# A change to a kernel

A Trainium2 kernel in raw Bass. Each change is traced through the code before it is run; then its result is given, and at the end why.

## The inputs

From the reference program:

~~~python
D_MODEL = 1024
BATCH = 1
SEQ = 1024
DEPTH = 1
DEC_BATCH = 8
DEC_SEQ = 8
PAST_LEN = 4096
PAGE_SIZE = 128
HEAD_DIM = 64
DILATED_GROUPS = ((128, 1), (512, 4), (2048, 16))
N_GROUPS = 3
H_A = 4
H_B = 4
D_A = N_GROUPS * H_A * HEAD_DIM
D_A_OUT = H_A * HEAD_DIM
D_B = H_B * HEAD_DIM
D_FF = 2816
CONV_W = 3
ROPE_THETA = 10000.0
EPS = 1e-6
Q_BLOCK = 128
SB_BIAS_INIT = -8.0
D_IN = 3 * D_A + 3 * D_B + 2 * D_MODEL
SPLITS = (D_A, 2 * D_A, 3 * D_A, 3 * D_A + D_B, 3 * D_A + 2 * D_B, 3 * D_A + 3 * D_B)
kernel_name = "hybrid_dilated_stickbreak_decoder_step"
_drawn_inputs = setup_inputs
def setup_inputs(seed: int = 0) -> dict:
    key = jax.random.key(seed)
    ks = jax.random.split(key, 24)
    f32 = jnp.float32
    def nrm(k, shape, scale):
        return jax.random.normal(k, shape, f32) * scale
    n_pages = PAST_LEN // PAGE_SIZE
    n_used = DEC_BATCH * n_pages
    n_pool = n_used + max(1, n_used // 4)
    perm = jax.random.permutation(ks[0], n_pool)
    page_table = perm[:n_used].reshape(DEC_BATCH, n_pages).astype(jnp.int32)
    win = [min(w, PAST_LEN) for (w, _) in DILATED_GROUPS]
    return {
        "x_prompt": nrm(ks[1], (BATCH, SEQ, D_MODEL), 1.0),
        "x_sample": nrm(ks[2], (DEC_BATCH, DEC_SEQ, D_MODEL), 1.0),
        "cache_kva1": nrm(ks[3], (DEPTH, DEC_BATCH, win[0], 2, H_A, HEAD_DIM), 1.0),
        "cache_kva2": nrm(ks[4], (DEPTH, DEC_BATCH, win[1], 2, H_A, HEAD_DIM), 1.0),
        "cache_kva3": nrm(ks[5], (DEPTH, DEC_BATCH, win[2], 2, H_A, HEAD_DIM), 1.0),
        "cache_kvb": nrm(ks[6], (DEPTH, n_pool, PAGE_SIZE, 2, H_B, HEAD_DIM), 1.0),
        "cache_conv": nrm(ks[7], (DEPTH, DEC_BATCH, CONV_W - 1, 2 * D_FF), 1.0),
        "page_table": page_table,
        "norm1_g": 1.0 + nrm(ks[8], (DEPTH, D_MODEL), 0.02),
        "w_in": nrm(ks[9], (DEPTH, D_MODEL, D_IN), D_MODEL ** -0.5),
        "b_gate": nrm(ks[10], (DEPTH, 2 * D_MODEL), 0.02),
        "w_proj_a": nrm(ks[11], (DEPTH, D_A_OUT, D_MODEL), D_A_OUT ** -0.5),
        "w_proj_b": nrm(ks[12], (DEPTH, D_B, D_MODEL), D_B ** -0.5),
        "w_o": nrm(ks[13], (DEPTH, D_MODEL, D_MODEL), D_MODEL ** -0.5),
        "norm2_g": 1.0 + nrm(ks[14], (DEPTH, D_MODEL), 0.02),
        "w_up": nrm(ks[15], (DEPTH, D_MODEL, 2 * D_FF), D_MODEL ** -0.5),
        "conv_w": nrm(ks[16], (DEPTH, CONV_W, 2 * D_FF), CONV_W ** -0.5),
        "conv_b": nrm(ks[17], (DEPTH, 2 * D_FF), 0.02),
        "w_down": nrm(ks[18], (DEPTH, D_FF, D_MODEL), D_FF ** -0.5),
        "sb_bias": SB_BIAS_INIT + nrm(ks[20], (DEPTH, H_B), 0.1),
        "norm_f_g": 1.0 + nrm(ks[19], (D_MODEL,), 0.02),
    }
def setup_inputs(seed=0):
    import zlib
    import numpy as np
    out = dict(_drawn_inputs(seed))
    spreads = {}
    factors = {'cache_kvb': 25.984,
     'norm1_g': 2.986,
     'b_gate': 8.0,
     'w_proj_b': 26.384,
     'norm2_g': 2.781,
     'conv_b': 3.682,
     'sb_bias': 64.0,
     'norm_f_g': 8.059}
    for name, (base, spread) in spreads.items():
        noise = np.random.default_rng([zlib.crc32(name.encode()), seed]).standard_normal(out[name].shape)
        drawn = base * np.exp(spread * noise) if base else spread * noise
        out[name] = __import__('jax').numpy.asarray(drawn.astype(out[name].dtype))
    for name, factor in factors.items():
        out[name] = (out[name] * factor).astype(out[name].dtype)
    return out
~~~

## The kernel

This version passes the check below. Parts that the changes do not touch are left out, as marked.

~~~python
from contextlib import ExitStack, contextmanager
import concourse.bass as bass
import numpy as np
from concourse import mybir
F32 = mybir.dt.float32
F32R = mybir.dt.float32r
I32 = mybir.dt.int32
ALU = mybir.AluOpType
ACT = mybir.ActivationFunctionType
AX = mybir.AxisListType
ds = bass.ds
P = 128
D = 1024
KD = D // P
SEQ = 1024
QT = SEQ // P
NB = 8
NS = 8
SROWS = NB * NS
ROWS = SEQ + SROWS
RT = QT + 1
HD = 64
# ... lines 23 to 35 left out
SCALE = HD ** -0.5
# ... lines 37 to 51 left out
def shape_constants():
    pos = np.concatenate([np.arange(SEQ), *[np.tile(PAST + np.arange(NS), NB)] * 2]).astype(np.float32)
    half = HD // 2
# ... lines 55 to 65 left out
    for part, (g, residue) in enumerate(((1, group), (2, 2 * group), (2, 2 * group + 1), (0, 0 * group))):
# ... lines 67 to 74 left out
    later = (a[:, None] >= a[None, :]).astype(np.float32)
# ... lines 76 to 82 left out
    after = (same & (group[:, None] > group[None, :])).astype(np.float32)
# ... lines 84 to 99 left out
    def sem(self, name):
        self.sems.append(self.nc.alloc_semaphore(f"{self.stage}_{name}"))
        return self.sems[-1]
# ... lines 103 to 109 left out
def front_stage(nc, K, a, o, hT_hi, hT_lo, zs, gs, copied):
    with stage(nc, "fr") as s:
# ... lines 112 to 128 left out
        zbank = [ps[:, (7 - j) * 512:(8 - j) * 512] for j in range(3)]
# ... lines 130 to 136 left out
        z_ready, rope_parts, rope_done, copy_done = (s.sem(n) for n in ("z_ready", "rope_parts", "rope_done", "copy_done"))
# ... lines 138 to 140 left out
        PLAIN, ROPED, NG = 3, 3, 2 * D // WCH
# ... lines 142 to 285 left out
        def _(dve):
            def variance(t):
                dve.wait_ge(ss_ready, t + 1)
                dve.tensor_scalar(var[:, t:t + 1], ss[:, t:t + 1], 1.0 / D, EPS, ALU.mult, ALU.add).then_inc(var_ready, 1)
            def inverse(t):
# ... lines 291 to 298 left out
                dve.tensor_scalar(t1[:, c], t2[:, c], -0.5, 1.5, ALU.mult, ALU.add).then_inc(chain, 1)
# ... lines 300 to 308 left out
            def h_rest(t):
                n, u = rows_of(t), t % 2
                dve.wait_ge(h_hi_done, t + 1)
                dve.tensor_tensor(hT_lo[:, :, t * P:t * P + n],
                                  tp[:, u * D:(u + 1) * D].rearrange("p (k r) -> p k r", k=KD)[:, :, 0:n],
                                  hT_hi[:, :, t * P:t * P + n].bitcast(F32), ALU.subtract).then_inc(h_lo_done, 1)
            def first_rest(i):
                dve.wait_ge(hi_done, i + 1)
                dve.tensor_tensor(w_lo[:, 0, 2 * i:2 * i + 2, :], raw[:, 0, 2 * i:2 * i + 2, :],
                                  w_hi[:, 0, 2 * i:2 * i + 2, :].bitcast(F32), ALU.subtract).then_inc(lo_done, 1)
            def rest(p):
                dve.wait_ge(hi_done, p + 4)
                dve.tensor_tensor(w_lo[:, p % 2, :, :], raw[:, p % 2, :, :], w_hi[:, p % 2, :, :].bitcast(F32),
                                  ALU.subtract).then_inc(lo_done, 1)
            def heads(ap, c):
                return ap[:, 0:c].rearrange("p (h d) -> p h d", d=HD)
            def rotate(p, t):
                half, i = HD // 2, (p - PLAIN) * RT + t
# ... lines 327 to 330 left out
                dve.wait_ge(z_ready, p * RT + t + 1)
                dve.tensor_tensor(a0, z, cos, ALU.mult).then_inc(rope_parts, 1)
                dve.tensor_tensor(b0[:, :, 0:half], z[:, :, half:HD], sin[:, :, 0:half], ALU.mult).then_inc(rope_parts, 1)
                dve.tensor_tensor(b0[:, :, half:HD], z[:, :, 0:half], sin[:, :, half:HD], ALU.mult).then_inc(rope_parts, 1)
                dve.wait_ge(z_stored[t % 3], stored(p, t))
                dve.wait_ge(rope_parts, 3 * i + 3)
                dve.tensor_tensor(zt[:, t % 3, 0:c], ra[:, 0:c], rb[:, 0:c], ALU.add).then_inc(rope_done, 1)
# ... lines 338 to 372 left out
        def _(pe):
# ... lines 374 to 382 left out
            def project(p, t):
# ... lines 384 to 392 left out
                if t == QT:
# ... lines 394 to 399 left out
                    last.then_inc(z_ready, 1)
# ... lines 401 to 411 left out
                last.then_inc(z_ready, 1)
# ... lines 413 to 448 left out
def copy_new_rows(eng, o, zs, copied):
    n = 0
    for g, w in enumerate(WINDOWS):
        w = min(w, SEQ)
        for part, c0 in enumerate((KA + 256 * g, VA + 256 * g)):
            cols = slice(part * 256, part * 256 + 256)
            eng.dma_start(o[f"p{g + 1}"][:, cols], zs[SEQ - w:SEQ, c0:c0 + 256]).then_inc(copied, 16)
# ... lines 456 to 469 left out
def prompt_dilated_stage(nc, K, a, zs, ls, oTd):
    with stage(nc, "pd") as s:
# ... lines 472 to 475 left out
        UNITS = [(g, t) for g in range(3) for t in range(QT)]
        H, N = len(UNITS), 2 * len(UNITS)
# ... lines 478 to 484 left out
        top, total, least = s.sb("top", [P, 3 * QT, 2]), s.sb("total", [P, 3 * QT, 2]), s.sb("least", [P, 3 * QT, 2])
        sbank, tbank, obank = s.psum("sbank", 2048), s.psum("tbank", 1024), s.psum("obank", 1024)
        q_in, k_in = [s.sem(f"q_in{i}") for i in range(4)], [s.sem(f"k_in{i}") for i in range(4)]
        v_in = [s.sem(f"v_in{i}") for i in range(2)]
        mask_in, turned, moved, s_ready, s_done, nm_done, exp_done, scaled = (s.sem(n) for n in (
# ... lines 490 to 544 left out
        def _(act):
            act.preload_act_table_set(EXP_LN)
            def move(e, dst, n):
                act.wait_ge(turned, e + 1)
                act.activation(dst, tbank[:, e % 2 * 512:e % 2 * 512 + n], ACT.Copy).then_inc(moved, 1)
# ... lines 550 to 552 left out
            def exps(n):
                hp, u = n // H, n % H
                g, t = UNITS[u]
                wide = len(near[u]) * P
# ... lines 557 to 567 left out
            def move_probs(n):
                if n >= 3:
                    act.wait_ge(v_done, n - 2)
                wide = at[n % H + 1] - at[n % H]
# ... lines 572 to 589 left out
        def _(dve):
            dve.wait_ge(mask_in, 16)
            def scores(n):
                hp, u = n // H, n % H
                g, t = UNITS[u]
                wide = len(near[u]) * P
# ... lines 596 to 604 left out
                dve.tensor_scalar(nm[:, hp, g, t, :], mx[:, hp, g, t, :], -SCALE, None, ALU.mult).then_inc(nm_done, 1)
            def log_sums(hp, g):
                dve.wait_ge(lden_done, 3 * hp + g + 1)
                dve.tensor_tensor(lse[:, hp, g, :, :], lden[:, hp, g, :, :], nm[:, hp, g, :, :], ALU.subtract).then_inc(lse_done, 1)
            def shares(hp):
# ... lines 610 to 616 left out
                dve.tensor_tensor(x, x, top[:, :, :].unsqueeze(2).to_broadcast([P, 3 * QT, 3, 2]), ALU.subtract).then_inc(tops_done, 1)
                dve.wait_ge(powers_done, hp + 1)
                dve.tensor_tensor(total[:, :, :], x[:, :, 0, :], x[:, :, 1, :], ALU.add).then_inc(chain, 1)
                dve.wait_ge(chain, c + 3)
                dve.tensor_tensor(total[:, :, :], total[:, :, :], x[:, :, 2, :], ALU.add).then_inc(chain, 1)
                dve.wait_ge(chain, c + 4)
                dve.tensor_tensor(total[:, :, :], total[:, :, :], den[:, hp].rearrange("p g t h -> p (g t) h"), ALU.mult).then_inc(chain, 1)
                dve.wait_ge(chain, c + 5)
                dve.reciprocal(least[:, :, :], total[:, :, :]).then_inc(chain, 1)
# ... lines 626 to 630 left out
            def scale(n):
                hp, u = n // H, n % H
                g, t = UNITS[u]
                wide = len(near[u]) * P
# ... lines 635 to 637 left out
            def read_out(hp):
                dve.wait_ge(v_done, (hp + 1) * H)
                for i in range(2):
                    dve.tensor_copy(oT[:, hp, i * 512:i * 512 + 512], obank[:, i * 512:i * 512 + 512]).then_inc(o_done, 1)
# ... lines 642 to 659 left out
        def _(pe):
            def turn_rows(u):
# ... lines 662 to 668 left out
                if u >= 2:
                    pe.wait_ge(moved, u - 1)
# ... lines 671 to 675 left out
            def scores(n):
# ... lines 677 to 679 left out
                pe.wait_ge(moved, u + 1)
                if n >= 2:
                    pe.wait_ge(s_done, 2 * n - 2)
                for h in range(2):
                    part, bank = slice(h * HD, h * HD + HD), (n % 2 * 2 + h) * 512
                    last = pe.matmul(sbank[:, bank:bank + len(keys) * P], qk[part, g, t, hp, :],
                                     qk[part, g, keys[0]:keys[-1] + 1, 2 + hp, :], start=True, stop=True)
                last.then_inc(s_ready, 1)
            def turn_probs(n):
                hp, u, e = n // H, n % H, H + n
                pe.wait_ge(scaled, 2 * n + 2)
                pe.wait_ge(moved, e - 1)
                for j in range(2 * len(near[u])):
                    last = pe.transpose(tbank[:, e % 2 * 512 + j * P:e % 2 * 512 + j * P + P],
                                        pr[:, hp, at[u] + j * P:at[u] + j * P + P], K["ident"][:, :])
                last.then_inc(turned, 1)
            def values(n):
                hp, u = n // H, n % H
                g, t = UNITS[u]
                keys = near[u]
                pe.wait_ge(moved, H + n + 1)
                if n == 0:
                    pe.wait_ge(v_in[0], 6 * 16)
                    pe.wait_ge(v_in[1], 2 * 16)
                if n == H:
                    pe.wait_ge(o_done, 2)
                for j, kt in enumerate(keys):
                    for h in range(2):
                        part, c = slice(h * HD, h * HD + HD), (h * len(keys) + j) * P
                        p = pT[:, n % 3, c:c + P]
                        v = vrow[:, g, kt, (2 * hp + h) * HD:(2 * hp + h) * HD + HD]
                        if g == 0:
                            last = pe.matmul(obank[part, t * P:t * P + P], v, p, start=(t % 4 == 0 and j == 0), stop=False,
                                             skip_group_check=True)
                        elif g == 1:
                            r, half = t // 2, t % 2
                            out = obank[part, half * 512:half * 512 + 512].rearrange("p (i r) -> p r i", r=4)[:, r, :]
                            last = pe.matmul(out, v, p, start=False, stop=False, skip_group_check=True)
                        else:
                            for half in range(2):
                                out = obank[part, half * 512:half * 512 + 512].rearrange(
                                    "p (i t r) -> p t r i", t=QT, r=2)[:, t, :, :]
                                last = pe.matmul(out, v, p.rearrange("p (r i) -> p r i", r=2)[:, :, 32 * half:32 * half + 32],
                                                 start=False, stop=(t == QT - 1), skip_group_check=True)
                last.then_inc(v_done, 1)
# ... lines 725 to 729 left out
            for n in range(H, N + 2 + H + LAG):
                if n < N:
                    scores(n)
                u = n - H - LAG - 1
                if 0 <= u < N:
                    turn_probs(u)
                if u >= 1:
                    values(u - 1)
def prompt_stick_stage(nc, K, G, a, zs, oTd, extra_pool):
    with stage(nc, "ps") as s:
# ... lines 740 to 743 left out
        C, wide = 4 * NS, NB * 4 * NS
        qpad, new_kT, new_sp, new_aw = G["qpad"], G["new_kT"], G["new_sp"], G["new_aw"]
        new_rows = G["kt"][0:SROWS].rearrange("p u x c -> p (u x c)")
        bias4, bias_c = s.sb("bias4", [P, 4]), s.sb("bias_c", [P, C])
        own, own01 = s.sb("own", [SROWS, wide]), s.sb("own01", [SROWS, wide])
        new_z, spread = s.sb("new_z", [SROWS, wide]), s.sb("spread", [SROWS, NB, 4, C])
        new_ex = spread[:, 0:2, :, :].rearrange("p b g c -> p (b g c)")
        bias_z = s.sb("bias_z", [P, 4])
        aT = s.sb("aT", [P, 3, 512])
        zbank, tbank, obank = s.psum("zbank", 2048), s.psum("tbank", 1024), s.psum("obank", 1024)
        row_in = [s.sem(f"row_in{t}") for t in range(QT)]
# ... lines 755 to 783 stand in the diff
        def length(p):
            return (PAIRS[p][0] + 1) * P
        def wave_cols(p, w):
# ... lines 787 to 792 stand in the diff
            if e % 2 == 0:
                eng.activation(dst, src, ACT.Copy).then_inc(page_moved[0], 1)
            else:
                eng.tensor_copy(dst, src).then_inc(page_moved[1], 1)
        @block.sync
        def _(sp):
            sp.dma_start(own_rows[:, 0, :], zs[2 * P:3 * P, QB:ZC]).then_inc(row_in[2], 16)
            sp.dma_start(G["kt"][0:SROWS].rearrange("p u x c -> p (u x c)")[:, 0:ZC], zs[SEQ:ROWS, :]).then_inc(G["rows_in"], 16)
            for t in range(3, QT):
                sp.dma_start(own_rows[:, t - 2, :], zs[t * P:t * P + P, QB:ZC]).then_inc(row_in[t], 16)
# ... lines 803 to 805 left out
            sp.dma_start(G["bias"][:, :], a["stick_bias"]).then_inc(own_in, 16)
            sp.dma_start(bias4[:, :], a["sb_bias"].partition_broadcast(P)).then_inc(own_in, 16)
            sp.dma_start(own[:, :], a["own"][0:SROWS, :]).then_inc(own_in, 16)
            sp.dma_start(own01[:, :], a["own01"][0:SROWS, :]).then_inc(own_in, 16)
            sp.dma_start(G["new_v"][:, :], zs[SEQ:ROWS, VB:VB + 256]).then_inc(own_in, 16)
            load_pages(sp, G, a, (0, 1), 0, 2)
            sp.wait_ge(turned, t_at[LONG, turns[LONG] - 1] + 1)
            load_pages(sp, G, a, (0, 1), 2, 3)
            sp.wait_ge(o_done, N)
            sp.dma_start(oTd[:, 2:4, :], oT[:, :, :]).then_inc(G["o_stored"], 16)
        @block.gpsimd
        def _(pool):
# ... lines 818 to 822 left out
            pool.wait_ge(turned, t_at[LONG, turns[LONG] - 1] + 1)
            load_pages(pool, G, a, (2, 3), 2, 3)
        @block.scalar
        def _(act):
            act.preload_act_table_set(EXP_LN)
            def move_rows(t):
                e = t_at["rows", t]
                act.wait_ge(turned, e + 1)
                act.activation(qk[:, t, :, :].rearrange("p j c -> p (j c)"), tbank[:, e % 2 * 512:e % 2 * 512 + 512],
                               ACT.Copy).then_inc(moved, 1)
# ... lines 833 to 842 stand in the diff
                act.wait_ge(odds_done, n + 1)
                if n >= 4:
                    act.wait_ge(a_done, n - 3)
                act.activation(soft[:, n % 4, 0:L], odds[:, n % 8, 0:L], ACT.Ln, bias=1.0).then_inc(soft_done, 1)
            def leave(n):
                L = length(n // 2)
# ... lines 849 to 870 stand in the diff
                    if it >= 1 and 2 + h < turns[it - 1]:
                        move_weights(it - 1, 2 + h)
# ... lines 873 to 881 stand in the diff
                    move_page(act, 2)
                if it == N:
                    move_page(act, 4)
                    move_page(act, 6)
                for h in range(2):
                    if 0 <= it + 1 < N:
                        soften(2 * it + 2 + h)
        @block.vector
        def _(dve):
            dve.tensor_scalar(bias_z[:, :], K["bias"][:, :], 1.0 / SCALE, None, ALU.mult).then_inc(bias_done, 1)
# ... lines 892 to 929 stand in the diff
                if p >= 4:
                    dve.wait_ge(turned, t_at[p - 4, turns[p - 4] - 1] + 1)
                for w in range(waves[p]):
                    c, i = wave_cols(p, w), w_at[p] + w
                    dve.wait_ge(z_ready, i + 1)
                    for h in range(2):
                        bank = (i % 2 * 2 + h) * 512
                        dve.tensor_scalar(odds[:, (2 * p + h) % 8, c], zbank[:, bank:bank + c.stop - c.start],
                                          bias_z[:, 2 * hp + h:2 * hp + h + 1], Z_MAX / SCALE, ALU.add,
                                          ALU.min).then_inc(z_done, 1)
            def scan(n):
                L = length(n // 2)
                dve.wait_ge(soft_done, n + 1)
                dve.tensor_tensor_scan(out=soft[:, n % 4, 0:L][:, ::-1], data0=soft[:, n % 4, 0:L][:, ::-1],
                                       data1=K["ones"][:, 0:1].to_broadcast([P, L]), initial=0.0,
                                       op0=ALU.add, op1=ALU.mult).then_inc(scanned, 1)
            def weigh(n):
                L = length(n // 2)
                dve.wait_ge(left_done, n + 1)
                dve.tensor_tensor(odds[:, n % 8, 0:L], odds[:, n % 8, 0:L], soft[:, n % 4, 0:L], ALU.mult).then_inc(a_done, 1)
            def read_out(p):
                qt, hp = PAIRS[p]
                dve.wait_ge(o_ready, p + 1)
                dve.tensor_copy(oT[:, hp, qt * P:qt * P + P], obank[:, p % 2 * 512:p % 2 * 512 + P]).then_inc(o_done, 1)
            for it in range(-2, N + 2):
# ... lines 955 to 974 stand in the diff
                    move_page(dve, 3)
                if it == N:
                    move_page(dve, 5)
                    move_page(dve, 7)
        @block.tensor
        def _(pe):
            def turn_rows(t):
                e = t_at["rows", t]
                if t < 2:
# ... lines 984 to 986 left out
                if e >= 2:
                    pe.wait_ge(moved, e - 1)
                for j in range(4):
                    last = pe.transpose(tbank[:, e % 2 * 512 + j * P:e % 2 * 512 + j * P + P],
                                        rows(t)[:, j * P:j * P + P], K["ident"][:, :])
                last.then_inc(turned, 1)
            def scores(p):
                qt, hp = PAIRS[p]
                pe.wait_ge(moved, t_at["rows", qt] + 1)
                for w in range(waves[p]):
                    i, c = w_at[p] + w, wave_cols(p, w)
                    diagonal = w == waves[p] - 1
                    if i >= 2:
                        pe.wait_ge(z_done, 2 * (i - 1))
                    for h in range(2):
                        part, bank = slice(h * HD, h * HD + HD), (i % 2 * 2 + h) * 512
                        last = pe.matmul(zbank[:, bank:bank + c.stop - c.start], qk[part, qt, hp, :],
                                         qk[part, c.start // P:c.stop // P, 2 + hp, :], start=True, stop=not diagonal)
                    if diagonal:
                        for h in range(2):
                            end = (i % 2 * 2 + h) * 512 + c.stop - c.start
# ... lines 1008 to 1035 stand in the diff
                    if e % 2 == 0:
                        pe.wait_ge(G["page_in"][0][e // 2], 64)
                    if e >= 4:
                        pe.wait_ge(page_moved[e % 2], e // 2 - 1)
                    for j in range(4):
                        last = pe.transpose(zbank[:, e % 4 * 512 + j * P:e % 4 * 512 + j * P + P],
                                            page_group(G, 0, e // 2)[:, j, e % 2 * P:e % 2 * P + P], K["ident"][:, :])
                    last.then_inc(page_turned, 1)
            def turn_weights(p, w):
                e = t_at[p, w]
                pe.wait_ge(a_done, 2 * p + 2)
                if e >= 2:
                    pe.wait_ge(moved, e - 1)
                for j in range(turned_blocks(p, w)):
                    for h in range(2):
                        c = e % 2 * 512 + (2 * j + h) * P
                        last = pe.transpose(tbank[:, c:c + P], odds[:, (2 * p + h) % 8, (2 * w + j) * P:(2 * w + j) * P + P],
                                            K["ident"][:, :])
                last.then_inc(turned, 1)
            def values(p, w):
                e, (qt, hp) = t_at[p, w], PAIRS[p]
# ... lines 1057 to 1096 stand in the diff
        return G["pages"][:, u * (PAGES // 2) + 4 * g:u * (PAGES // 2) + 4 * g + n, :]
    half = slice(512, SEQ) if u == 2 else slice(0, 512)
    if g < 2:
        return G["odds"][:, 4 * g:4 * g + n, half]
    if g == 2:
        return G["soft"][:, 0:n, half]
    t = half.start // P
    return G["qk"][:, t:t + n, :, :].rearrange("p t j c -> p t (j c)")
def load_pages(eng, G, a, groups, first, last, consumed=None):
    for k in range(first, last):
# ... lines 1107 to 1109 left out
        for g in groups:
# ... lines 1111 to 1116 left out
            else:
                b = k // 3
                src = (a["cache2"][b].rearrange("(k r) c -> k r c", r=4),
                       a["cache3"][b].rearrange("(k r) c -> k r c", r=16)[:, 0:4, :],
                       a["cache3"][b].rearrange("(k r) c -> k r c", r=16)[:, 4:8, :],
                       a["cache1"][b].unsqueeze(1))[g]
                eng.dma_start(page_group(G, k, g, 4 if g < 3 else 1), src).then_inc(G["page_in"][u][g], 16)
def sample_stage(nc, K, G, a, zs, oTd, early):
    with stage(nc, "sm") as s:
        C = 4 * NS
# ... lines 1127 to 1129 left out
        bias_z, fold = G["bias_z"], s.sb("fold", [P, C])
        after, same = s.sb("after", [P, P]), s.sb("same", [P, P])
        mask = s.sb("mask", [P, 512])
        kt = G["kt"]
# ... lines 1134 to 1137 left out
        top, tops4, parts = s.sb("top", [1, C]), s.sb("tops4", [1, 2, 4, C]), s.sb("parts", [P, C])
        out = s.sb("out", [P, 3, 256])
        oT, oT_a = s.sb("oT", [P, 2, SROWS]), s.sb("oT_a", [P, 2, SROWS])
        qpad, new_kT, new_aw, new_v, total = G["qpad"], G["new_kT"], G["new_aw"], G["new_v"], G["total"]
        vnew = K["lead"][:, :].rearrange("p (b c) -> p b c", b=NB)
        tbank, zbank, abank, small = s.psum("tbank", 2048), s.psum("zbank", 1024), s.psum("abank", 512), s.psum("small", 512)
        obank, carry_sum, top_sum, xbank, maxima_row = small[:, 0:256], small[:, 256:257], small[:, 257:258], small[:, 264:264 + 3 * C], small[0:1, 384:512]
        small_in, vnew_in = s.sem("small_in"), s.sem("vnew_in")
        turned, moved = s.sem("turned"), [s.sem("act_moved"), s.sem("dve_moved")]
        z_ready, z_done, odds_done, soft_done, scanned, left_done, a_done = (s.sem(n) for n in (
            "z_ready", "z_done", "odds_done", "soft_done", "scanned", "left_done", "a_done"))
# ... lines 1149 to 1158 left out
        def landed(k, g):
            return sum(64 if is_stick(i) else 16 for i in range(k % SLOTS, k + 1, SLOTS))
# ... lines 1161 to 1187 left out
        def move(eng, k, e):
# ... lines 1189 to 1191 left out
            eng.wait_ge(z_ready, k)
            dst, src = kt[:, u, e // 2, 0:n], tbank[:, bank:bank + n]
            if u == 0:
                eng.activation(dst, src, ACT.Copy).then_inc(moved[0], 1)
            else:
                eng.tensor_copy(dst, src).then_inc(moved[1], 1)
        @block.scalar
        def _(act):
            act.preload_act_table_set(EXP_LN)
            for k in range(STEPS):
                u, more = k % 2, k + 1 < STEPS
                if is_stick(k):
                    m = stick(k)
                    v = m % 2
                    act.wait_ge(z_done, k + 1)
                    act.activation(odds[:, u, :], odds[:, u, :], ACT.Exp, scale=SCALE).then_inc(odds_done, 1)
# ... lines 1208 to 1240 left out
        def _(dve):
            def exponents(k):
                u = k % 2
                dve.wait_ge(z_ready, k + 1)
                if k >= 2:
                    dve.wait_ge(a_turned, k - 1)
                dve.tensor_scalar(odds[:, u, :], zbank[:, u * 512:u * 512 + 512], bias_z[:, :], Z_MAX / SCALE,
                                  ALU.add, ALU.min).then_inc(z_done, 1)
            def suffix_sums(k):
# ... lines 1250 to 1254 left out
                dve.tensor_tensor_scan(out=suffix[:, v, ::-1], data0=soft[:, v, ::-1],
                                       data1=K["ones"][:, 0:1].to_broadcast([P, 512]), initial=0.0,
                                       op0=ALU.add, op1=ALU.mult).then_inc(scanned, 1)
# ... lines 1258 to 1261 left out
            def carried(k):
# ... lines 1263 to 1266 left out
                dve.scalar_tensor_tensor(out=nbias[:, v:v + 1], in0=carry_sum, scalar=-1.0,
                                         in1=total[:, m // 2:m // 2 + 1], op0=ALU.mult, op1=ALU.subtract).then_inc(nbias_done, 1)
            def maxima(k):
                u, b = k % 2, k // 3
                w = b % 2
                dve.wait_ge(z_ready, k + 1)
# ... lines 1273 to 1277 left out
                dve.tensor_tensor_reduce(out=odds[:, u, :], in0=zbank[:, u * 512:u * 512 + 512], in1=mask[:, :], scale=1.0,
                                         scalar=-3e38, op0=ALU.add, op1=ALU.max, accum_out=mx[:, w:w + 1]).then_inc(z_done, 1)
                dve.wait_ge(z_done, k + 1)
                dve.tensor_scalar(nm[:, w:w + 1], mx[:, w:w + 1], -SCALE, None, ALU.mult).then_inc(nm_done, 1)
            def tops(k):
# ... lines 1283 to 1288 left out
                dve.tensor_copy(tops4[:, b % 2, :, :], top[:, :].unsqueeze(1).to_broadcast([1, 4, C])).then_inc(top_done, 1)
            def peaks(k):
# ... lines 1291 to 1296 left out
                dve.scalar_tensor_tensor(out=peak[:, w:w + 1], in0=top_sum, scalar=-SCALE, in1=nm[:, w:w + 1],
                                         op0=ALU.mult, op1=ALU.subtract).then_inc(peak_done, 1)
            def move_weights(k):
                u = k % 2
                dve.wait_ge(a_turned, k + 1)
                if k >= 2:
                    dve.wait_ge(v_done, k - 1)
                dve.tensor_copy(awT[:, u, :, :].rearrange("p j c -> p (j c)"), abank[:, :]).then_inc(a_moved, 1)
# ... lines 1305 to 1316 left out
            def place(b):
                dve.wait_ge(x_ready, 2 * b + 1)
                for hp in range(2):
                    for h in range(2):
                        part, c = slice(h * HD, h * HD + HD), hp * C + (2 * hp + h) * NS
                        dve.tensor_copy(oT[part, hp, b * NS:b * NS + NS], xbank[part, c:c + NS]).then_inc(x_done, 1)
            def place_shared(b):
                dve.wait_ge(x_ready, 2 * b + 2)
                dve.reciprocal(parts[:, :], xbank[:, 2 * C:3 * C]).then_inc(least_done, 1)
                dve.wait_ge(least_done, b + 1)
                for hp in range(2):
                    for h in range(2):
                        part, c = slice(h * HD, h * HD + HD), (2 * hp + h) * NS
                        dve.tensor_tensor(oT_a[part, hp, b * NS:b * NS + NS], xbank[part, hp * C + c:hp * C + c + NS],
                                          parts[part, c:c + NS], ALU.mult).then_inc(x_done, 1)
# ... lines 1332 to 1369 left out
        def _(pe):
            def turn(k):
                for e in range(8):
# ... lines 1373 to 1376 left out
                    if i >= 4:
                        pe.wait_ge(moved[hp], i // 2 - 1)
# ... lines 1379 to 1382 left out
            def scores(k):
                for hp in range(2):
                    if k:
                        pe.wait_ge(moved[hp], 4 * k)
                if k >= 2:
                    pe.wait_ge(z_done, k - 1)
# ... lines 1389 to 1414 left out
                last.then_inc(z_ready, 1)
# ... lines 1416 to 1425 left out
            def turn_maxima(k):
                b = k // 3
                pe.wait_ge(z_done, k + 1)
# ... lines 1429 to 1437 left out
            def turn_weights(k):
                pe.wait_ge(a_done, k + 1)
                if k:
                    pe.wait_ge(a_moved, k)
                for j in range(4):
                    last = pe.transpose(abank[:, j * P:j * P + P], odds[:, k % 2, j * P:j * P + P], K["ident"][:, :])
                last.then_inc(a_turned, 1)
            def values(k):
                u = k % 2
                if k:
                    pe.wait_ge(o_done, k)
                pe.wait_ge(a_moved, k + 1)
                if is_stick(k):
                    pe.wait_ge(nbias_done, stick(k) + 1)
                else:
                    pe.wait_ge(peak_done, k // 3 + 1)
                def add(g, w, v, first, final, row=0):
                    return pe.matmul(obank[C * g:C * g + C, 0:256], w, v, start=first, stop=final,
                                     tile_position=(row, C * g), skip_group_check=True)
                if is_stick(k):
                    for j in range(4):
                        for g in range(4):
                            last = add(g, awT[:, u, j, C * g:C * g + C], page(k, 4 * g + j)[:, 256:512], j == 0, j == 3)
                else:
                    b = k // 3
                    if b == 0:
                        pe.wait_ge(vnew_in, 48)
                    for j, at in enumerate((lambda g: g, lambda g: 4 + 2 * g, lambda g: 5 + 2 * g)):
                        for g in range(4):
                            add(g, awT[:, u, j, C * g:C * g + C], page(k, at(g))[:, 256:512], j == 0, False)
                    for g in range(4):
                        part = slice(C * g, C * g + C)
                        last = add(g, awT[part, u, 3, part], page(k, 12)[part, 256:512], False, g > 0, C * g)
                        if g == 0:
                            last.then_inc(near_done, 1)
                    pe.wait_ge(near_done, b + 1)
                    last = add(0, awT[C:C + 3 * NS, u, 3, 0:C], vnew[C:C + 3 * NS, b, :], False, True, C)
                last.then_inc(v_done, 1)
# ... lines 1476 to 1512 left out
def tail_stage(nc, K, a, o, zs, gs, early):
    with stage(nc, "tl") as s:
        PAIRS = FT // 2
# ... lines 1516 to 1528 left out
        gate, part, gain, xn, c, dn_raw, dn_lo1 = shared(
# ... lines 1530 to 1544 left out
        before = s.sb("before", [P, 2 * FT, 2 * NB])
# ... lines 1546 to 1551 left out
        zbank = [ps[:, b * 512:b * 512 + 512] for b in (2, 3, 0, 1)]
# ... lines 1553 to 1559 left out
        wo_hi_done, wo_lo_done, z_ready, x_added = (s.sem(n) for n in ("wo_hi_done", "wo_lo_done", "z_ready", "x_added"))
# ... lines 1561 to 1786 left out
        def _(dve):
# ... lines 1788 to 1839 left out
            def convolve(j, i):
                u = ups[:, i * 1536:i * 1536 + 1536]
                t, n = j + i * FT, (j * 2 + i) * TAPS
                news, wide = c[:, i, SEQ:ROWS].rearrange("p (b r) -> p b r", r=NS), ue[:, i, :, :]
# ... lines 1844 to 1878 left out
            def add(i):
# ... lines 1880 to 1942 left out
            def convolve_part(n):
                (c0, c1), bank, t = ROWCHUNKS[n], last_u[n], 2 * FT - 1
                end, base = min(c1, SEQ), (0, 2, 6)[n]
                news, wide = c[:, 1, SEQ:ROWS].rearrange("p (b r) -> p b r", r=NS), ue[:, 1, :, :]
# ... lines 1947 to 2140 left out
def program(nc, a, o, scratch):
    zs, gs, oTd = scratch["zs"], scratch["gs"], scratch["oTd"]
    with ExitStack() as ctx:
        s = Store(nc, ctx, "all")
        K = {}
# ... lines 2146 to 2156 left out
        with ExitStack() as c1:
# ... lines 2158 to 2163 left out
            G = {"pages": s1.sb("pages", [P, PAGES, 512]), "odds": s1.sb("odds", [P, 8, SEQ]), "soft": s1.sb("soft", [P, 4, SEQ]),
                 "qk": s1.sb("qk", [P, QT, 4, P]), "oT": s1.sb("oT", [P, 2, SEQ]), "o_stored": s1.sem("o_stored"),
                 "bias": s1.sb("bias", [P, 1]), "bias_z": s1.sb("bias_z", [P, 1]), "total": s1.sb("total", [P, NB]),
                 "qpad": s1.sb("qpad", [P, 8, NB, 4 * NS]), "new_kT": s1.sb("new_kT", [P, 8, SROWS]),
                 "new_sp": s1.sb("new_sp", [SROWS, NB, 4 * NS]), "new_aw": s1.sb("new_aw", [SROWS, NB, 4 * NS]),
                 "new_v": s1.sb("new_v", [SROWS, 256]),
                 "table": s1.sb("table", [1, NB * PAGES], I32), "table_in": s1.sem("table_in"),
                 "kt": s1.sb("kt", [P, 2, 4, 512]), "rows_in": s1.sem("rows_in"),
# ... lines 2172 to 2229 left out
~~~

## The check

Each version is built for the chip and then run in the instruction-level simulator with its race detector on. The run must end, and the outputs must be finite and agree with the reference within bounds. A version can fail by a data race, a semaphore race, a deadlock, NaN or inf, wrong values, a read of memory that it has not written, or a refusal by the build. The simulator fills memory that was never written with NaN and refuses most reads of bytes that still belong to an earlier tile.

## Change 1, to the kernel above

~~~diff
--- before.py
+++ after.py
@@ -755,29 +755,35 @@
         bias_done, turned, moved, o_ready, o_done = (s.sem(n) for n in ("bias_done", "turned", "moved", "o_ready", "o_done"))
         z_ready, z_done, odds_done, soft_done, scanned, left_done, a_done = (s.sem(n) for n in (
             "z_ready", "z_done", "odds_done", "soft_done", "scanned", "left_done", "a_done"))
-        own_in, rows_turned, zeroed, padded, chain_a, chain_d = (s.sem(n) for n in (
-            "own_in", "rows_turned", "zeroed", "padded", "chain_a", "chain_d"))
-        new_z_ready, c_done, spread_done, sums_ready, sums_taken = (s.sem(n) for n in (
-            "new_z_ready", "c_done", "spread_done", "sums_ready", "sums_taken"))
+        own_in, zeroed, padded, chain_a, chain_d, c_done, spread_done = (s.sem(n) for n in (
+            "own_in", "zeroed", "padded", "chain_a", "chain_d", "c_done", "spread_done"))
         page_turned, page_moved = s.sem("page_turned"), [s.sem("act_page_moved"), s.sem("dve_page_moved")]
-        ORDER = (0, 4, 6, 7, 5, 3, 2, 1)
+        ORDER = (0, 1, 4, 6, 7, 5, 3, 2)
+        TURN_NEW, SCORE_NEW, SUM_NEW = 2, 4, 6
         PAIRS = [(qt, hp) for qt in ORDER for hp in range(2)]
         new_tiles = [range(max(ORDER[:u], default=-1) + 1, qt + 1) for u, qt in enumerate(ORDER)]
         LONG = max(p for p, (qt, _) in enumerate(PAIRS) if qt >= QT // 2)
         N = len(PAIRS)
         waves = [qt // 4 + 1 for qt, _ in PAIRS]
         turns = [qt // 2 + 1 for qt, _ in PAIRS]
-        w_at = [sum(waves[:p]) for p in range(N + 1)]
-        t_at, count = {}, 0
+        w_at = [sum(waves[:p]) + sum(q < p for q in (TURN_NEW, SCORE_NEW, SUM_NEW)) for p in range(N + 1)]
+        t_at, a_at, count = {}, {}, 0
         for it in range(-2, N + 1):
+            for w in range(turns[it - 1] if it >= 1 else 0):
+                if w == 2:
+                    break
+                t_at[it - 1, w] = count
+                count += 1
             if 0 <= it + 2 < N and PAIRS[it + 2][1] == 0:
                 for t in new_tiles[(it + 2) // 2]:
                     t_at["rows", t] = count
                     count += 1
-            if it >= 1:
-                for w in range(turns[it - 1]):
-                    t_at[it - 1, w] = count
-                    count += 1
+            for w in range(2, turns[it - 1] if it >= 1 else 0):
+                t_at[it - 1, w] = count
+                count += 1
+        for p in range(N):
+            for w in range(turns[p]):
+                a_at[p, w] = len(a_at)
         block = s.ctx.enter_context(nc.Block())
         def rows(t):
             return lead[:, t, :] if t < 2 else own_rows[:, t - 2, :]
@@ -787,6 +793,10 @@
             return slice(w * 512, min(length(p), w * 512 + 512))
         def turned_blocks(p, w):
             return min(2, PAIRS[p][0] + 1 - 2 * w)
+        def wave_after(p):
+            return w_at[p] + waves[p]
+        def wave_banks(i):
+            return zbank[:, i % 2 * 1024:i % 2 * 1024 + 1024]
         def move_page(eng, e):
             eng.wait_ge(page_turned, e + 1)
             dst, src = G["kt"][:, e % 2, e // 2, :], zbank[:, e % 4 * 512:e % 4 * 512 + 512]
@@ -833,10 +843,10 @@
             def move_weights(p, w):
                 e, n = t_at[p, w], 2 * P * turned_blocks(p, w)
                 act.wait_ge(turned, e + 1)
-                act.activation(aT[:, e % 3, 0:n], tbank[:, e % 2 * 512:e % 2 * 512 + n], ACT.Copy).then_inc(moved, 1)
+                act.activation(aT[:, a_at[p, w] % 3, 0:n], tbank[:, e % 2 * 512:e % 2 * 512 + n], ACT.Copy).then_inc(moved, 1)
             def take_odds(n):
                 L = length(n // 2)
-                act.wait_ge(z_done, 2 * w_at[n // 2 + 1] + n % 2 - 1)
+                act.wait_ge(z_done, 2 * wave_after(n // 2) + n % 2 - 1)
                 act.activation(odds[:, n % 8, 0:L], odds[:, n % 8, 0:L], ACT.Exp, scale=SCALE).then_inc(odds_done, 1)
             def soften(n):
                 L = length(n // 2)
@@ -849,22 +859,22 @@
                 act.wait_ge(scanned, n + 1)
                 act.activation(soft[:, n % 4, 0:L], soft[:, n % 4, 0:L], ACT.Exp, scale=-1.0).then_inc(left_done, 1)
             def soften_new():
-                act.wait_ge(chain_d, 1)
+                act.wait_ge(z_done, 2 * wave_after(SCORE_NEW) + 2)
                 act.activation(new_ex[:, :], new_z[:, :], ACT.Abs).then_inc(chain_a, 1)
                 act.wait_ge(chain_a, 1)
                 act.activation(new_ex[:, :], new_ex[:, :], ACT.Exp, scale=-1.0).then_inc(chain_a, 1)
                 act.wait_ge(chain_a, 2)
                 act.activation(new_ex[:, :], new_ex[:, :], ACT.Ln, bias=1.0).then_inc(chain_a, 1)
             def weigh_new():
-                act.wait_ge(chain_d, 5)
+                act.wait_ge(chain_d, 3)
                 act.activation(new_aw[:, :, :].rearrange("p b c -> p (b c)"), new_z[:, :], ACT.Exp).then_inc(chain_a, 1)
             for it in range(-2, N + 1):
+                if it >= 1:
+                    for w in range(min(2, turns[it - 1])):
+                        move_weights(it - 1, w)
                 if 0 <= it + 2 < N and PAIRS[it + 2][1] == 0:
                     for t in new_tiles[(it + 2) // 2]:
                         move_rows(t)
-                if it >= 1:
-                    for w in range(min(2, turns[it - 1])):
-                        move_weights(it - 1, w)
                 for h in range(2):
                     if 0 <= it < N:
                         leave(2 * it + h)
@@ -873,9 +883,9 @@
                 for h in range(2):
                     if 0 <= it + 1 < N:
                         take_odds(2 * it + 2 + h)
-                if it == 1:
+                if it == SCORE_NEW:
                     soften_new()
-                if it == 3:
+                if it == SUM_NEW:
                     weigh_new()
                 if it == N - 1:
                     move_page(act, 0)
@@ -892,38 +902,45 @@
             dve.memset(qpad[:, :, :, :], 0.0).then_inc(zeroed, 1)
             dve.wait_ge(bias_done, 1)
             def pad_new():
+                z = wave_banks(wave_after(TURN_NEW))
+                turned_q = z[:, 0:512].rearrange("p (j b i) -> p j b i", j=8, i=NS)
                 dve.wait_ge(zeroed, 1)
-                dve.wait_ge(rows_turned, 2)
-                for j in range(8):
+                dve.wait_ge(z_ready, wave_after(TURN_NEW) + 1)
+                for odd in range(2):
                     for h in range(2):
-                        part, c = slice(h * HD, h * HD + HD), (2 * (j % 2) + h) * NS
-                        dve.tensor_copy(qpad[part, j, :, c:c + NS],
-                                        obank[part, j * SROWS:(j + 1) * SROWS].rearrange("p (b i) -> p b i", i=NS)).then_inc(padded, 1)
-                dve.tensor_copy(new_kT[:, :, :].rearrange("p j c -> p (j c)"), obank[:, 512:1024]).then_inc(padded, 1)
+                        part, c = slice(h * HD, h * HD + HD), (2 * odd + h) * NS
+                        dve.tensor_copy(qpad[part, odd::2, :, c:c + NS], turned_q[part, odd::2, :, :]).then_inc(padded, 1)
+                flat = new_kT[:, :, :].rearrange("p j c -> p (j c)")
+                for half in range(2):
+                    dve.tensor_copy(flat[:, half * 256:half * 256 + 256], z[:, 512 + half * 256:768 + half * 256]).then_inc(z_done, 1)
             def bias_new():
+                z = wave_banks(wave_after(SCORE_NEW))
                 dve.wait_ge(own_in, 80)
                 dve.tensor_copy(bias_c[:, :].rearrange("p (h i) -> p h i", i=NS),
                                 bias4[:, :].unsqueeze(2).to_broadcast([P, 4, NS])).then_inc(c_done, 1)
                 dve.tensor_scalar(G["bias_z"][:, :], G["bias"][:, :], 1.0 / SCALE, None, ALU.mult).then_inc(c_done, 1)
                 dve.wait_ge(c_done, 2)
-                dve.wait_ge(new_z_ready, 1)
-                dve.scalar_tensor_tensor(out=new_z[:, :].rearrange("p (b c) -> p b c", b=NB),
-                                         in0=obank[0:SROWS, 512:512 + wide].rearrange("p (b c) -> p b c", b=NB), scalar=SCALE,
-                                         in1=bias_c[0:SROWS, :].unsqueeze(1).to_broadcast([SROWS, NB, C]),
-                                         op0=ALU.mult, op1=ALU.add).then_inc(chain_d, 1)
+                dve.wait_ge(z_ready, wave_after(SCORE_NEW) + 1)
+                for half in range(2):
+                    cols = slice(half * wide // 2, half * wide // 2 + wide // 2)
+                    dve.scalar_tensor_tensor(out=new_z[:, cols].rearrange("p (b c) -> p b c", c=C),
+                                             in0=z[0:SROWS, cols].rearrange("p (b c) -> p b c", c=C), scalar=SCALE,
+                                             in1=bias_c[0:SROWS, :].unsqueeze(1).to_broadcast([SROWS, NB // 2, C]),
+                                             op0=ALU.mult, op1=ALU.add).then_inc(z_done, 1)
             def sums_new():
                 dve.wait_ge(chain_a, 3)
                 dve.scalar_tensor_tensor(out=new_ex[:, :], in0=new_z[:, :], scalar=0.0, in1=new_ex[:, :],
                                          op0=ALU.max, op1=ALU.add).then_inc(chain_d, 1)
+                dve.wait_ge(chain_d, 1)
+                dve.tensor_tensor(new_sp[:, :, :].rearrange("p b c -> p (b c)"), new_ex[:, :], own01[:, :], ALU.mult).then_inc(chain_d, 1)
                 dve.wait_ge(chain_d, 2)
-                dve.tensor_tensor(new_sp[:, :, :].rearrange("p b c -> p (b c)"), new_ex[:, :], own01[:, :], ALU.mult).then_inc(chain_d, 1)
-                dve.wait_ge(chain_d, 3)
                 dve.tensor_copy(spread[:, :, :, :], new_sp[:, :, :].unsqueeze(2).to_broadcast([SROWS, NB, 4, C])).then_inc(spread_done, 1)
             def take_sums():
-                dve.wait_ge(sums_ready, 1)
-                dve.tensor_copy(G["total"][:, :], obank[:, 512:512 + NB]).then_inc(sums_taken, 1)
-                dve.tensor_tensor(new_z[:, :], new_z[:, :], obank[0:SROWS, 768:768 + wide], ALU.subtract).then_inc(chain_d, 1)
-                dve.wait_ge(chain_d, 4)
+                z = wave_banks(wave_after(SUM_NEW))
+                dve.wait_ge(z_ready, wave_after(SUM_NEW) + 1)
+                dve.tensor_copy(G["total"][:, :], z[:, 512:512 + NB]).then_inc(z_done, 1)
+                dve.tensor_tensor(new_z[:, :], new_z[:, :], z[0:SROWS, 0:wide], ALU.subtract).then_inc(z_done, 1)
+                dve.wait_ge(z_done, 2 * wave_after(SUM_NEW) + 2)
                 dve.tensor_tensor(new_z[:, :], new_z[:, :], own[:, :], ALU.add).then_inc(chain_d, 1)
             def exponents(p):
                 _, hp = PAIRS[p]
@@ -955,20 +972,20 @@
                 for h in range(2):
                     if 0 <= it < N:
                         weigh(2 * it + h)
+                if it + 1 == TURN_NEW:
+                    pad_new()
+                if it + 1 == SCORE_NEW:
+                    bias_new()
+                if it + 1 == SUM_NEW:
+                    take_sums()
                 if it + 2 < N:
                     exponents(it + 2)
                 if it >= 2:
                     read_out(it - 2)
-                if it == 2:
-                    take_sums()
                 for h in range(2):
                     if 0 <= it + 1 < N:
                         scan(2 * it + 2 + h)
-                if it == -1:
-                    pad_new()
-                if it == 0:
-                    bias_new()
-                if it == 1:
+                if it == SCORE_NEW:
                     sums_new()
                 if it == N - 1:
                     move_page(dve, 1)
@@ -1008,28 +1025,34 @@
                             last = pe.matmul(zbank[:, end - P:end], K["strict"][:, :], K["ident"][:, :], start=False, stop=True)
                     last.then_inc(z_ready, 1)
             def turn_new():
+                i = wave_after(TURN_NEW)
+                pe.wait_ge(z_done, 2 * (i - 1))
                 pe.wait_ge(G["rows_in"], 16)
                 for which, base in enumerate((QA, KA)):
                     for j in range(8):
                         c = base + j * P if j < 6 else (QB, KB)[which] + (j - 6) * P
-                        last = pe.transpose(obank[:, which * 512 + j * SROWS:which * 512 + (j + 1) * SROWS],
+                        last = pe.transpose(wave_banks(i)[:, which * 512 + j * SROWS:which * 512 + (j + 1) * SROWS],
                                             new_rows[:, c:c + P], K["ident"][0:SROWS, 0:SROWS])
-                    last.then_inc(rows_turned, 1)
+                last.then_inc(z_ready, 1)
             def score_new():
-                pe.wait_ge(padded, 17)
+                i = wave_after(SCORE_NEW)
+                pe.wait_ge(z_done, 2 * (i - 1))
+                pe.wait_ge(padded, 4)
                 for hp in range(2):
-                    last = pe.matmul(obank[0:SROWS, 512:512 + wide], new_kT[:, 6 + hp, :],
+                    last = pe.matmul(wave_banks(i)[0:SROWS, 0:wide], new_kT[:, 6 + hp, :],
                                      qpad[:, 6 + hp, :, :].rearrange("p b c -> p (b c)"), start=(hp == 0), stop=(hp == 1))
-                last.then_inc(new_z_ready, 1)
+                last.then_inc(z_ready, 1)
             def sum_new():
-                pe.wait_ge(chain_d, 3)
-                pe.matmul(obank[0:SROWS, 768:768 + wide], K["later"][0:SROWS, 0:SROWS],
+                i = wave_after(SUM_NEW)
+                pe.wait_ge(z_done, 2 * (i - 1))
+                pe.wait_ge(chain_d, 2)
+                pe.matmul(wave_banks(i)[0:SROWS, 0:wide], K["later"][0:SROWS, 0:SROWS],
                           new_sp[:, :, :].rearrange("p b c -> p (b c)"), start=True, stop=True)
                 pe.wait_ge(spread_done, 1)
                 for b in range(NB):
-                    last = pe.matmul(obank[:, 512 + b:513 + b], spread[:, b, :, :].rearrange("p g c -> p (g c)"),
+                    last = pe.matmul(wave_banks(i)[:, 512 + b:513 + b], spread[:, b, :, :].rearrange("p g c -> p (g c)"),
                                      K["ones"][0:SROWS, 0:1], start=True, stop=True)
-                last.then_inc(sums_ready, 1)
+                last.then_inc(z_ready, 1)
             def turn_pages(e0):
                 pe.wait_ge(z_done, 2 * w_at[N])
                 for e in range(e0, e0 + 4):
@@ -1057,40 +1080,39 @@
                 pe.wait_ge(moved, e + 1)
                 if w == 0 and p >= 2:
                     pe.wait_ge(o_done, p - 1)
-                if w == 0 and p == 1:
-                    pe.wait_ge(sums_taken, 1)
-                    pe.wait_ge(chain_d, 4)
                 for j in range(turned_blocks(p, w)):
                     kt = 2 * w + j
                     for h in range(2):
                         part, v = slice(h * HD, h * HD + HD), 512 + (2 * hp + h) * HD
                         last = pe.matmul(obank[part, p % 2 * 512:p % 2 * 512 + P], rows(kt)[:, v:v + HD],
-                                         aT[:, e % 3, (2 * j + h) * P:(2 * j + h) * P + P], start=(kt == 0), stop=(kt == qt),
+                                         aT[:, a_at[p, w] % 3, (2 * j + h) * P:(2 * j + h) * P + P], start=(kt == 0), stop=(kt == qt),
                                          skip_group_check=True)
                 if kt == qt:
                     last.then_inc(o_ready, 1)
             for it in range(-2, N + 1):
+                if it >= 1:
+                    for w in range(min(2, turns[it - 1])):
+                        turn_weights(it - 1, w)
+                if it + 1 == TURN_NEW:
+                    turn_new()
+                if it + 1 == SCORE_NEW:
+                    score_new()
+                if it + 1 == SUM_NEW:
+                    sum_new()
                 if it + 2 < N:
                     if PAIRS[it + 2][1] == 0:
                         for t in new_tiles[(it + 2) // 2]:
                             turn_rows(t)
                     scores(it + 2)
-                if it == -1:
-                    turn_new()
-                if it == 0:
-                    score_new()
-                if it == 2:
-                    sum_new()
                 if it == N - 1:
                     turn_pages(0)
                 if it == N:
                     turn_pages(4)
                 if it >= 1:
-                    turn_weights(it - 1, 0)
-                    for w in range(1, turns[it - 1]):
-                        turn_weights(it - 1, w)
-                        values(it - 1, w - 1)
-                    values(it - 1, turns[it - 1] - 1)
+                    for w in range(turns[it - 1]):
+                        values(it - 1, w)
+                        if w + 2 < turns[it - 1]:
+                            turn_weights(it - 1, w + 2)
 def page_group(G, k, g, n=4):
     u = k % SLOTS
     if u < 2:
~~~

### Trace

1. Hunks in order.
 - Semaphores: `rows_turned`, `new_z_ready`, `sums_ready` and `sums_taken` go. `ORDER` changes, `w_at` reserves three extra waves, `t_at` is renumbered and `a_at` numbers the `aT` slots.
 - Helpers `wave_after` and `wave_banks` (two banks of `zbank`).
 - ACT: `aT` slot index, `take_odds` count, `soften_new` and `weigh_new` waits, weights moved before rows.
 - DVE: `pad_new`, `bias_new`, `sums_new` and `take_sums` read `zbank` and count on `z_done`; their places in the loop change.
 - PE: `turn_new`, `score_new` and `sum_new` write `zbank` and count on `z_ready`; `values` loses two waits; the loop is reordered.

2. Constants by hand. `PAIRS` has qt 0,0,1,1,4,4,6,6,7,7,5,5,3,3,2,2 and N=16. `waves` is 1 for p 0..3 and 12..15, else 2. `turns` is 1,1,1,1,3,3,4,4,4,4,3,3,2,2,2,2. `w_at` is 0,1,2,4,5,8,10,13,... and `w_at[16]` = 24+3 = 27. Extra waves: `wave_after(2)`=3, `wave_after(4)`=7, `wave_after(6)`=12. These are the gaps in `w_at`, so each wave number is used once.

3. Does PE raise `z_ready` in wave order? At it=1 PE runs `turn_new` before `scores(3)` and after `scores(2)`, giving increments 1,2,3,4. `score_new` at it=3 falls between `scores(4)` (waves 5,6) and `scores(5)` (8,9). `sum_new` at it=5 falls between waves 10,11 and 13. DVE calls its three functions at the same it, just before `exponents(it + 2)`. Each extra wave gives exactly two `z_done` increments: two `new_kT` copies, two halves of `new_z`, and the total copy plus the subtraction. The final count is 54, which `turn_pages` waits for through `2 * w_at[N]`.

4. Are the banks free? Wave 3 uses columns 1024..2047 and waits `z_done` 4, so waves 0 and 1 are read. Wave 7 waits 12 and uses the same half, last used by wave 5. Wave 12 waits 22 and uses columns 0..1023, last used by wave 10. DVE reads wave 3 while PE may write wave 4 in the other two banks, so no bank is shared at that point.

5. The query half of wave 3 is read by four copies that raise `padded`, not `z_done`. Wave 5 reuses that bank after `pe.wait_ge(z_done, 8)`, and `padded` is waited for only later, in `score_new`. Can a padded copy still be reading? Increments 7 and 8 sit on the two `new_kT` copies, issued after the four padded copies on the same engine. The Trainium skill's page on VectorE says the next op does not start until the pipe empties, except for instructions that are not held. The PSUM page calls the VectorE queue strict FIFO. The earlier reads precede the later completion, since one pipe streams both in order. The page's warning concerns a later op reading stale data, and this is a read finished before a later write. It stands as the thinnest ordering in the change, but it is ordered.

6. Who writes what `score_new` reads? `qpad` comes from the memset (`zeroed` waited for by DVE) and four copies, hence `padded` 4. `new_kT` comes from increments 7 and 8, and the wait for 12 covers them. Shapes: `qpad[part, odd::2, :, c:c+NS]` is [64,4,8,8], and so is `turned_q[part, odd::2]`. That is three free dimensions on legal DVE operands, with PSUM as the one tensor input. Column c = (2·odd+h)·8 is the old `j % 2` rule.

7. The chain of new rows. `bias_new` gives `z_done` 15 and 16; `soften_new` waits 2·7+2 = 16. Its three `chain_a` steps lead to `sums_new` (wait 3). `chain_d` 1 covers the sum and 2 covers `new_sp`, and the `spread` copy overwrites `new_ex` only after 2. `sum_new` waits `chain_d` 2 and `spread_done` 1. `take_sums` raises 25 and 26, waits 26, and adds `own` as `chain_d` 3; `weigh_new` waits 3. The old numbers 4 and 5 have no remaining waiter in the printed lines.

8. Can that stall? At it=4 ACT runs `take_odds(10,11)`, `soften_new`, then `soften`. DVE runs `scan(10,11)` and then `sums_new`. `soften_new` needs only DVE's it=3 work, so both proceed. At it=5 `sum_new` needs DVE's it=4 work, and before it `turn_weights(4,0..1)` needs `a_done` 10 from it=4. No cycle appears.

9. `t_at` against the queues: rows0=0, rows1=1, (0,0)=2, (1,0)=3, rows 2..4 = 4..6, (2,0)=7, (3,0)=8, rows 5,6 = 9,10, (4,0..2)=11..13. PE issues weights 0 and 1, rows, then weights 2 and 3 between values; ACT moves weights 0 and 1, rows, then `2 + h` beside `leave`. The orders match. Turn e waits `moved` e-1, so the bank two back is drained.

10. Can `aT` be overwritten early? Slot a reuses slot a-3. PE issues values(p,0) before turn(p,2) and values(p,1) before turn(p,3). Turn(p,0) and turn(p,1) follow all values of p-1. ACT moves only after `turned`, and the skill's TensorE page says matmuls complete in program order. Slot a-3 has been read.

11. Does `values` still need the removed waits? `obank` no longer holds the new rows' data; `values(0)` and `values(1)` are its first writers in the printed lines, and p≥2 waits `o_done`.

12. Does the new `ORDER` hurt tiles or pages? `new_tiles` is [0],[1],[2,3,4],[5,6],[7], and each scored pair has every tile up to qt moved. `LONG` is 11; p 12..15 have length at most 512, so the upper halves of `odds` and `soft` and `qk` tiles 4..7 are free once turn (11,2) is signalled.

13. Page turns at the end: `turn_pages(0)` at it=15 needs `z_done` 54 from `exponents(15)` at it=13. `turn_pages(4)` needs pages moved at it=15, whose `read_out(13)` needs values from it=14. It runs through.

14. Weighing: counts, banks and producers agree. The riskiest access is wave 5's overwrite of the query columns read by the `padded` copies; it is closed by `pe.wait_ge(z_done, 2 * (i - 1))` with the `new_kT` copies following in DVE order. The forecast is a pass, with a residual chance that the race detector objects there.

Verdict before the run: it passes the check (chance of passing: 80 in 100).

### Result

The version deadlocked.

~~~text
DeadlockException: Deadlock detected!
simulate(): machine quiescent with 29 timeline(s) still parked — deadlock:
  core 0 I-5422: parked on SemWait { wait: SyncWait { sync_type: semaphore, id: 134, ant_name: Some("ps_turned"), wait_mode: sem_ge_imm, wait_value: Some(40), wait_reg: None }, receive_overhead_ns: 0 }
  core 0 I-5676: parked on SemWait { wait: SyncWait { sync_type: semaphore, id: 134, ant_name: Some("ps_turned"), wait_mode: sem_ge_imm, wait_value: Some(40), wait_reg: None }, receive_overhead_ns: 8 }
  core 0 I-5792: parked on SemWait { wait: SyncWait { sync_type: semaphore, id: 134, ant_name: Some("ps_turned"), wait_mode: sem_ge_imm, wait_value: Some(14), wait_reg: None }, receive_overhead_ns: 8 }
  core 0 I-6125: parked on SemWait { wait: SyncWait { sync_type: semaphore, id: 143, ant_name: Some("ps_left_done"), wait_mode: sem_ge_imm, wait_value: Some(12), wait_reg: None }, receive_overhead_ns: 7 }
[cut]
~~~

## Trying a fix

Three printed waits form a cycle at `it=5`; the rest is cut. I-5792 is ACT in `move_weights(4, 2)`: `t_at[4, 2]`=13, so `ps_turned` 14. I-6125 is DVE in `weigh(11)`: `ps_left_done` 12 comes from `leave(11)`, behind that move. PE issues `turn_weights(4, 2)` only after `scores(7)`. Its second wave, 14, waits `z_done` 26, but counts 25 and 26 come from `take_sums`, which the change put behind `weigh(11)`. The two `ps_turned` 40 waits are the `LONG` page loads, held up downstream. DVE must therefore release the extra wave before its `weigh` calls. Calling it there keeps the wave numbers; an earlier `SUM_NEW` would wait on `sums_new` too soon. `bias_new` and `pad_new` have the same placement and move too, though `turns[2]` and `turns[0]` are 1.

~~~diff
--- before.py
+++ after.py
@@ -970,7 +970,4 @@
                 dve.tensor_copy(oT[:, hp, qt * P:qt * P + P], obank[:, p % 2 * 512:p % 2 * 512 + P]).then_inc(o_done, 1)
             for it in range(-2, N + 2):
-                for h in range(2):
-                    if 0 <= it < N:
-                        weigh(2 * it + h)
                 if it + 1 == TURN_NEW:
                     pad_new()
@@ -979,4 +976,7 @@
                 if it + 1 == SUM_NEW:
                     take_sums()
+                for h in range(2):
+                    if 0 <= it < N:
+                        weigh(2 * it + h)
                 if it + 2 < N:
                     exponents(it + 2)
~~~

`sum_new` needs `a_done` 10, `chain_d` 2 and `spread_done` 1, all from DVE's `it=4`, so `take_sums` can run before `weigh(10)`. Its counts stay 25 and 26 and release wave 14. `pad_new` and `bias_new` likewise need no later DVE work. The remaining risk is a race the deadlock hid, chiefly wave 5 writing over query columns whose `padded` reads PE has not counted, or an ordering that rests on a left-out line. Chance of passing: 80 in 100.

The patched version passed the check.

The pass bears out that draining the extra wave before `weigh` breaks the cycle; the patched version was not run on a chip. "Three printed waits form a cycle" is wrong: two of the printed waits belong to it, and PE's 26 follows from the code. "DVE must therefore release the extra wave before its `weigh` calls" is stricter than needed: `leave(10)` comes before `move_weights(4, 2)` on ACT, so of the two calls only `weigh(11)` is held up by it. The patch cures the fault. It gives up the overlap of `weigh` with each extra wave. Moving `pad_new` and `bias_new` was not tested alone.

## Why change 1 failed

The deciding rule comes from the code: each engine meets its waits in issue order, so a count raised late in one queue also holds back all that another queue issues behind the wait for it. Before the change the sums lay in `obank` and raised `sums_taken` and `chain_d`. No score wave waited for them; on PE only `values(1, 0)` did. The Trainium skill's page on debugging hangs lists unsatisfiable semaphore waits as a cause, so a chip would hang too (not run).

The trace in hindsight. Step 8 went wrong. It said "At it=5 `sum_new` needs DVE's it=4 work" and ended with "No cycle appears." The first is true of `sum_new` itself, but the call behind it on PE, `scores(7)`, was not traced.

Step 4 tested only the entry of waves 3, 7 and 12, with waits 4, 12 and 22, and not the waits of the waves that follow them. Wave 13 needs 24, which `exponents(6)` gives in iteration 4; the next one needs the extra wave's own increments.

Setting DVE's iteration 5 (`weigh`, then `take_sums`) beside ACT's `move_weights(it - 1, 2 + h)` between the two `leave` calls would have shown the circle. In iteration 3, wave 9 needs 16 from `bias_new`, but `turns[2]` is 1, so no third turn blocks `leave`.

Step 13's "It runs through" is false of the failing version, where no engine gets there; it holds for the patched version. Step 9's matching turn order does not exclude a cycle through other semaphores. Step 1 is wrong about `sums_new`: it reads `new_z` and `new_ex`, not `zbank`, and counts on `chain_a`, `chain_d` and `spread_done`. Step 7 has its counts right.

To carry over. When work is inserted as an extra slot in a double-buffered sequence, trace the waits of the two slots after it, not only its own. Check that the engine freeing the slot meets no wait, before doing so, that depends on what the producer issues after them.
